# A change to a kernel

A Trainium2 kernel in raw Bass. Each change is traced through the code before it is run; then its result is given, and at the end why.

## The inputs

From the reference program:

~~~python
D_MODEL = 1024
BATCH = 1
SEQ = 512
DEPTH = 2
GRID_W = 64
Q_BLOCK = 128
ROPE_THETA = 10000.0
EPS = 1e-6
N_HEADS_A = 8
N_KV_A = 2
GROUP_A = N_HEADS_A // N_KV_A
HEAD_DIM_A = 64
WIDTH_A = N_HEADS_A * HEAD_DIM_A
N_HEADS_B = 8
Q_LORA = 384
KV_LORA = 256
QK_NOPE = 64
QK_ROPE = 32
V_DIM_B = 64
WIDTH_B = N_HEADS_B * V_DIM_B
IN_SIZES = (WIDTH_A, N_KV_A * HEAD_DIM_A, N_KV_A * HEAD_DIM_A, Q_LORA, KV_LORA, QK_ROPE, D_MODEL, D_MODEL)
IN_COLS = sum(IN_SIZES)
N_MOD = 6
N_EXPERTS = 16
N_GROUPS = 4
EXPERTS_PER_GROUP = N_EXPERTS // N_GROUPS
TOP_K = 2
D_EXPERT = 512
MOE_BLOCK = 128
kernel_name = "hybrid_gqa_mla_grouped_moe_encoder"
_drawn_inputs = setup_inputs
def setup_inputs(seed: int = 0) -> dict:
    key = jax.random.key(seed)
    ks = jax.random.split(key, 22)
    f32 = jnp.float32
    nrm = lambda k, shape, s: jax.random.normal(k, shape, f32) * s
    gain = lambda k, shape: 1.0 + 0.01 * jax.random.normal(k, shape, f32)
    return {
        "x": nrm(ks[0], (BATCH, SEQ, D_MODEL), 1.0),
        "c": nrm(ks[1], (BATCH, D_MODEL), 1.0),
        "w_ada": nrm(ks[2], (DEPTH, D_MODEL, N_MOD * D_MODEL), 0.5 * D_MODEL ** -0.5),
        "b_ada": nrm(ks[3], (DEPTH, N_MOD * D_MODEL), 0.01),
        "norm1": gain(ks[4], (DEPTH, D_MODEL)),
        "w_in": nrm(ks[5], (DEPTH, D_MODEL, IN_COLS), D_MODEL ** -0.5),
        "q_norm_a": gain(ks[6], (DEPTH, HEAD_DIM_A)),
        "k_norm_a": gain(ks[7], (DEPTH, HEAD_DIM_A)),
        "q_a_norm": gain(ks[8], (DEPTH, Q_LORA)),
        "kv_norm": gain(ks[9], (DEPTH, KV_LORA)),
        "w_q_b": nrm(ks[10], (DEPTH, Q_LORA, N_HEADS_B * (QK_NOPE + QK_ROPE)), Q_LORA ** -0.5),
        "w_kv_b": nrm(ks[11], (DEPTH, KV_LORA, N_HEADS_B * (QK_NOPE + V_DIM_B)), KV_LORA ** -0.5),
        "w_proj_a": nrm(ks[12], (DEPTH, WIDTH_A, D_MODEL), WIDTH_A ** -0.5),
        "w_proj_b": nrm(ks[13], (DEPTH, WIDTH_B, D_MODEL), WIDTH_B ** -0.5),
        "w_o": nrm(ks[14], (DEPTH, D_MODEL, D_MODEL), D_MODEL ** -0.5),
        "norm2": gain(ks[15], (DEPTH, D_MODEL)),
        "w_router": nrm(ks[16], (D_MODEL, N_EXPERTS), D_MODEL ** -0.5),
        "router_bias": nrm(ks[17], (N_EXPERTS,), 0.01),
        "w1": nrm(ks[18], (DEPTH, N_EXPERTS, D_MODEL, D_EXPERT), D_MODEL ** -0.5),
        "w3": nrm(ks[19], (DEPTH, N_EXPERTS, D_MODEL, D_EXPERT), D_MODEL ** -0.5),
        "w2": nrm(ks[20], (DEPTH, N_EXPERTS, D_EXPERT, D_MODEL), D_EXPERT ** -0.5),
        "norm_f": gain(ks[21], (D_MODEL,)),
    }
def setup_inputs(seed=0):
    import zlib
    import numpy as np
    out = dict(_drawn_inputs(seed))
    spreads = {}
    factors = {'norm1': 5.885,
     'q_norm_a': 8.0,
     'k_norm_a': 8.0,
     'q_a_norm': 8.0,
     'kv_norm': 8.0,
     'norm_f': 5.486}
    for name, (base, spread) in spreads.items():
        noise = np.random.default_rng([zlib.crc32(name.encode()), seed]).standard_normal(out[name].shape)
        drawn = base * np.exp(spread * noise) if base else spread * noise
        out[name] = __import__('jax').numpy.asarray(drawn.astype(out[name].dtype))
    for name, factor in factors.items():
        out[name] = (out[name] * factor).astype(out[name].dtype)
    return out
~~~

## The kernel

This version passes the check below. Parts that the changes do not touch are left out, as marked.

~~~python
from contextlib import ExitStack
import numpy as np
import concourse.bass as bass
from concourse import mybir
P = 128
D = 1024
SEQ = 512
NT = SEQ // P
NC = D // P
DEPTH = 2
NMOD = 6
GRID_W = 64
# ... lines 13 to 37 left out
PASSES = 11
# ... lines 39 to 61 left out
MOE_LOADS = ((0, 0, 0), (0, 1, 1), (0, 2, 2), (1, 0, 3), (1, 1, 4), (2, 0, 5), (3, 0, 6),
             (2, 1, 7), (3, 1, 0), (1, 2, 3), (4, 0, 1), (4, 1, 4), (2, 2, 5), (3, 2, 7),
             (5, 0, 2), (5, 1, 3), (4, 2, 6), (6, 0, 0), (7, 0, 5), (6, 1, 1), (7, 1, 2),
# ... lines 65 to 71 stand in the diff
AW = 2048
C_ID, C_UT, C_CA, C_SA, C_CB, C_SB, C_IO = 0, 128, 256, 384, 512, 576, 640
# ... lines 74 to 76 left out
def slot_loads(k):
    return sum(LOADS[j] for j in range(k % R, k + 1, R))
# ... lines 79 to 84 stand in the diff
    s = MOE_SLOT[j, m]
    n = [load for load in MOE_LOADS if load[2] == s].index((j, m, s)) + 1
    return n + (PRE[s] + sum(LOADS[s::R]) if s < R else 0)
def constants():
# ... lines 89 to 95 left out
    pos = np.arange(SEQ)
# ... lines 97 to 123 left out
def trunk(nc, x_in, c_in, w_ada, b_ada, norm1, w_in, q_norm_a, k_norm_a, q_a_norm, kv_norm, w_q_b,
# ... lines 125 to 132 left out
    ys_d = nc.dram_tensor("ys_d", [SEQ * 2, D], f32, kind="Internal").ap()
# ... lines 134 to 145 left out
    with ExitStack() as ctx:
        def sb(name, shape, dt=f32):
            return ctx.enter_context(nc.sbuf_tensor(name, shape, dt))
        def sem(name):
            return ctx.enter_context(nc.semaphore(name))
        ring = sb("ring", [P, R, 4096])
        x = sb("x", [P, NT, D])
        hT = sb("hT", [P, NC, SEQ])
# ... lines 154 to 156 left out
        reg_d = sb("reg_d", [P, 2560])
        vb = sb("vb", [P, NT, 4 * HD])
        reg_f = sb("reg_f", [P, 2048])
# ... lines 160 to 183 left out
        gw = sb("gw", [P, 2, NT])
# ... lines 185 to 187 left out
        idy = sb("idy", [P, 1], i32)
        ident = cst[:, C_ID:C_ID + P]
        utri_b = cst[:, C_UT:C_UT + P // 2].bitcast(b16)
        ones_b = cst[:, C_ON:C_ON + P // 2].bitcast(b16)
        iota_b = cst[:, C_IB:C_IB + P // 2].bitcast(b16)
# ... lines 193 to 198 left out
        cy = [r.rearrange("p (b k n) -> p b k n", b=2, k=2)[:, b] for r in (reg_a[:, :], reg_b[:, 0:4096]) for b in range(2)]
# ... lines 200 to 213 left out
        g1_row, g2_row, nf_row = (reg_c[:, k * D:(k + 1) * D] for k in range(3))
        qlT = reg_d[:, 0:1536].rearrange("p (c n) -> p c n", c=3)
        kvlT = reg_d[:, 1536:2560].rearrange("p (c n) -> p c n", c=2)
        ysb = reg_d[:, 0:2048].rearrange("p (b n) -> p b n", b=2)
        prob = reg_f[:, 0:2048].rearrange("p (b s n) -> p b s n", b=2, s=2)
# ... lines 219 to 221 left out
        sum_w = [r.rearrange("p (c n) -> p c n", c=4) for r in (ring[:, 5, 3584:4096], reg_d[:, 2048:2560], reg_b[:, 5120:5632])]
# ... lines 223 to 225 left out
        zsq = reg_f[:, 0:1280].rearrange("p (b n) -> p b n", b=2)
        rot = reg_f[:, 1280:1920].rearrange("p (b n) -> p b n", b=2)
        rot_b = reg_f[:, 0:512].rearrange("p (b n) -> p b n", b=2)
        sg_m = reg_f[:, :].rearrange("p (b g n) -> p b g n", b=2, g=2)
        nx_w = vb[:, :, :].rearrange("p t n -> p (t n)").rearrange("p (c n) -> p c n", c=NC)
        nx_acc = reg_d[:, 0:2048]
        wo_t = reg_f[:, 0:1024].rearrange("p (b n) -> p b n", b=2)
        sq_j = reg_f[:, 1024:2048]
        def rt(k):
            return reg_f[:, k * 64:(k + 1) * 64].rearrange("p (t e) -> p t e", t=NT)
        score, biased, oh1, oh2, r_b = (rt(k) for k in (0, 1, 2, 3, 5))
        ra_b = reg_f[:, 256:288].bitcast(b16)
        r_s = reg_f[:, 448:640]
        oh12 = reg_f[:, 128:256].rearrange("p (k n) -> p k n", k=2)
        oh_x = reg_f[:, 1536:1664].rearrange("p (k n) -> p k n", k=2)
        row_k = reg_f[:, 744:752]
        pass_k = reg_f[:, 752:760]
        chosen = reg_f[:, 768:768 + 16 * PASSES].bitcast(b16).rearrange("p (q w n) -> p q w n", q=2 * NT, w=4)
        chosen_x = reg_f[:, 768:1024].bitcast(b16).rearrange("p (q w n) -> p q w n", q=2 * NT, w=4)
        slot_of = reg_f[:, 1024:1536].bitcast(b16).rearrange("p (q n) -> p q n", n=P)
        beat, beat_g = (reg_f[:, at:at + 12 * n].rearrange("p (g e k) -> p g e k", e=EG, k=EG - 1) for at, n in ((1024, 4 * NT), (1216, NT)))
# ... lines 247 to 252 stand in the diff
        beyond = reg_f[:, 1024:1024 + 8 * (PASSES + 1)].rearrange("p (q n) -> p q n", n=PASSES + 1)
        in_pass = reg_f[:, 1152:1152 + 8 * PASSES].rearrange("p (q n) -> p q n", n=PASSES)
# ... lines 255 to 262 left out
        def slot(s, a, n):
            if s == R:
                return hT[:, :, :].rearrange("p c n -> p (c n)")[:, 0:a * n].rearrange("p (a n) -> p a n", a=a)
# ... lines 266 to 270 left out
            return ring[:, k % R, 0:3 * 384].rearrange("p (a n) -> p a n", a=3)
# ... lines 272 to 277 stand in the diff
            return bank[4 + k % 4]
# ... lines 279 to 302 left out
        x2 = sem("x_after_moe")
        x1 = sem("x_after_mixer")
        sq_s = sem("square_sums")
# ... lines 306 to 354 left out
        h1_r, h3_r = sem("h1_ready"), sem("h3_ready")
        sge_s = sem("h1_sigmoid")
# ... lines 357 to 362 stand in the diff
        ov_sl = sem("extra_slots_of_tokens")
# ... lines 364 to 373 left out
        ov_ye = sem("extra_out_read")
# ... lines 375 to 380 left out
        def wait(eng, s, value):
            eng.wait_ge(s, value)
            eng.sem_inc(ticks, 1)
        def extra_blocks(eng, blocks, tables, body, new_table=None):
            most = eng.value_load(flag_i[0:1, 0:1], min_val=0, max_val=SEQ)
            with eng.If(most > 0):
                with eng.Fori(0, eng.snap((most + (P - 1)) >> 7)) as b:
# ... lines 388 to 390 left out
                    with eng.Fori(0, E) as e:
                        n = eng.value_load(cnt_i[0:1, bass.ds(e, 1)], min_val=0, max_val=SEQ)
# ... lines 393 to 396 left out
        def _(sp):
            sp.dma_start(cond[:, 0, :], c_in[0].rearrange("(p c) -> p c", c=NC)).then_inc(cond_in, 16)
            def load_x(t):
                sp.dma_start(x[:, t, :], x_in[0, t * P:(t + 1) * P, :]).then_inc(x_in_s[min(t, 1)], 16)
# ... lines 401 to 410 left out
            def load(k, dst_shape, src):
                a, n = dst_shape
                sp.dma_start(slot(k % R, a, n), src).then_inc(w_rdy[k % R], 16)
# ... lines 414 to 423 left out
            for l in range(DEPTH):
# ... lines 425 to 479 left out
                def load_w2(j, e):
                    s = MOE_SLOT[j, 2]
                    sp.dma_start(slot(s, 4, D), w2_v[l * E + e]).then_inc(w_rdy[s], 16)
# ... lines 483 to 494 left out
                wait(sp, xg_s[0], l * (16 * gathers(0)) + 16)
# ... lines 496 to 504 left out
                wait(sp, h1_r, l * PASSES + 1)
                load_w3(3, rank[3])
                wait(sp, h1_r, l * PASSES + 1)
                load_w2(1, rank[1])
                rank[4] = expert_at(4)
                wait(sp, h3_r, l * PASSES + 1)
                load_w1(4, rank[4])
                wait(sp, h3_r, l * PASSES + 1)
                load_w3(4, rank[4])
                wait(sp, h1_r, l * PASSES + 2)
                load_w2(2, rank[2])
                wait(sp, h3_r, l * PASSES + 2)
                load_w2(3, rank[3])
                rank[5] = expert_at(5)
                wait(sp, y_r, (l * PASSES + 1) * 2)
                load_w1(5, rank[5])
                wait(sp, y_r, (l * PASSES + 1) * 2)
                load_w3(5, rank[5])
                wait(sp, h1_r, l * PASSES + 3)
                load_w2(4, rank[4])
                rank[6] = expert_at(6)
                wait(sp, h3_r, l * PASSES + 3)
                load_w1(6, rank[6])
                rank[7] = expert_at(7)
                wait(sp, y_r, (l * PASSES + 2) * 2)
                load_w1(7, rank[7])
                wait(sp, h1_r, l * PASSES + 4)
                load_w3(6, rank[6])
                wait(sp, h1_r, l * PASSES + 4)
                load_w3(7, rank[7])
                wait(sp, h3_r, l * PASSES + 4)
                load_w2(5, rank[5])
                rank[8] = expert_at(8)
                wait(sp, h3_r, l * PASSES + 4)
                load_w1(8, rank[8])
                wait(sp, y_r, (l * PASSES + 3) * 2)
                load_w3(8, rank[8])
                wait(sp, h1_r, l * PASSES + 5)
                load_w2(6, rank[6])
                wait(sp, h1_r, l * PASSES + 5)
                load_w2(7, rank[7])
                rank[9] = expert_at(9)
                wait(sp, h3_r, l * PASSES + 5)
                load_w1(9, rank[9])
                wait(sp, h3_r, l * PASSES + 5)
                load_w3(9, rank[9])
                wait(sp, y_r, (l * PASSES + 4) * 2)
                load_w2(8, rank[8])
                rank[10] = expert_at(10)
                wait(sp, y_r, (l * PASSES + 4) * 2)
                load_w1(10, rank[10])
                rank[11] = expert_at(11)
                wait(sp, h1_r, l * PASSES + 6)
                load_w1(11, rank[11])
                wait(sp, h3_r, l * PASSES + 6)
                load_w3(10, rank[10])
                wait(sp, y_r, (l * PASSES + 5) * 2)
                load_w3(11, rank[11])
                wait(sp, y_r, (l * PASSES + 5) * 2)
                load_w2(9, rank[9])
                rank[12] = expert_at(12)
                wait(sp, h1_r, l * PASSES + 7)
                load_w1(12, rank[12])
                wait(sp, h3_r, l * PASSES + 7)
                load_w3(12, rank[12])
                wait(sp, y_r, (l * PASSES + 6) * 2)
                load_w2(10, rank[10])
                wait(sp, h1_r, l * PASSES + 8)
                load_w2(11, rank[11])
                rank[13] = expert_at(13)
                wait(sp, h1_r, l * PASSES + 8)
                load_w1(13, rank[13])
                wait(sp, h3_r, l * PASSES + 8)
                load_w3(13, rank[13])
                wait(sp, h3_r, l * PASSES + 8)
                load_w2(12, rank[12])
                rank[14] = expert_at(14)
                wait(sp, y_r, (l * PASSES + 7) * 2)
                load_w1(14, rank[14])
                rank[15] = expert_at(15)
                wait(sp, h1_r, l * PASSES + 9)
                load_w1(15, rank[15])
                wait(sp, h3_r, l * PASSES + 9)
                load_w3(14, rank[14])
                wait(sp, y_r, (l * PASSES + 8) * 2)
                load_w3(15, rank[15])
                wait(sp, y_r, (l * PASSES + 8) * 2)
# ... lines 592 to 608 stand in the diff
                    sp.dma_start(slot(5, 4, D), w2_v[l * E + e]).then_inc(ov_w, 16)
# ... lines 610 to 619 stand in the diff
            wait(sp, out_st, 16 * NT)
        @block.gpsimd
        def _(pool):
# ... lines 623 to 626 left out
            for w, g in ((0, norm1), (1, norm2)):
                pool.dma_start(gain_n[:, w * DEPTH:(w + 1) * DEPTH, :], g.rearrange("l (p c) -> p l c", c=NC)).then_inc(c_in_s, 16)
# ... lines 629 to 631 left out
            pool.sem_inc(x2, 1)
            wait(pool, x_in_s[1], 16 * (NT - 1))
            pool.sem_inc(x2, NT - 1)
# ... lines 635 to 637 left out
            for l in range(DEPTH):
                wait(pool, x2, l * NT + NT)
# ... lines 640 to 643 left out
                if l < DEPTH - 1:
# ... lines 645 to 653 left out
                b11, b12 = hT[:, 0:4, 0:256], hT[:, 0:4, 256:512]
                b21, b22 = hT[:, 4:8, 0:256], hT[:, 4:8, 256:512]
                wait(pool, nat_r, l * 16 + 16)
                pool.tensor_tensor(tok_w[:, 0], b12, b11, ALU.subtract).then_inc(tw_s, 1)
                pool.tensor_tensor(b12, b22, b12, ALU.subtract).then_inc(tw_s, 1)
                wait(pool, tw_s, l * 4 + 2)
# ... lines 660 to 665 stand in the diff
                pool.dma_start(nf_row, norm_f.partition_broadcast(P)).then_inc(row_ld, 16)
# ... lines 667 to 670 left out
                def gather(p):
# ... lines 672 to 674 left out
                    pool.indirect_dma_start(xg[:, b, :], None, xn_d, bass.IndirectOffsetOnAxis(table[:, p:p + 1], 0),
                                            bounds_check=SEQ - 1, oob_is_err=False).then_inc(xg_s[b], 16)
                def scatter(p):
                    b = p % 2
                    wait(pool, y_e, (l * PASSES + p) * 2 + 2)
                    pool.indirect_dma_start(ys_d, bass.IndirectOffsetOnAxis(table[:, PASSES + p:PASSES + p + 1], 0), ysb[:, b, :], None,
                                            bounds_check=2 * SEQ - 1, oob_is_err=False).then_inc(ys_st[b], 16)
                wait(pool, tb_s, l * 2 + 1)
                wait(pool, x1, l * 8 + 8)
# ... lines 684 to 690 stand in the diff
                def body(e, n):
                    wait(pool, ov_free, n + 1)
                    pool.tensor_copy(idx[:, 0:1], table[:, bass.ds(e, 1)]).then_inc(ov_i, 1)
                    pool.tensor_copy(idy[:, 0:1], table[:, bass.ds(e + E, 1)]).then_inc(ov_i, 1)
                    wait(pool, ov_i, n * 2 + 2)
# ... lines 696 to 708 stand in the diff
                pool.sem_inc(ov_all, 1)
        @block.scalar
        def _(act):
# ... lines 712 to 726 left out
            def modulated(l, g0, t, scale, shift, chunks=2):
                for k in range(chunks):
                    act.wait_ge(tr_r, l * TR + (g0 + 2 * t + k + 1))
                    for c in range(4):
                        cc = 4 * k + c
                        ins = A(hT[:, cc, t * P:(t + 1) * P], bank[(g0 + k) % 2][:, c * P:(c + 1) * P], ACT.Identity,
                                scale=scale(cc), bias=shift(cc))
                    ins.then_inc(tr_e, 1)
            def evac(l, g, dst, **kw):
                act.wait_ge(tr_r, l * TR + (g + 1))
                A(dst, bank[g % 2][0:dst.shape[0], 0:SEQ], ACT.Identity, **kw).then_inc(tr_e, 1)
# ... lines 738 to 744 left out
            for l in range(DEPTH):
                warm_root(l + 1)
                for t in range(NT):
                    act.wait_ge(x2, l * NT + (t + 1))
# ... lines 749 to 753 left out
                for i, (at, n) in enumerate(Z_ITEMS):
# ... lines 755 to 761 left out
                        A(stz[:, :, 0:10], stz[:, :, 0:10], ACT.Sqrt).then_inc(zrt_s, 1)
# ... lines 763 to 769 stand in the diff
                        elif i == 0:
                            A(z[:, t, 0:512].rearrange("p (j s d) -> p s j d", s=2, j=4),
                              src[:, :].rearrange("p (s j d) -> p s j d", s=2, j=4), ACT.Copy).then_inc(z_e, 1)
                        else:
                            A(z[:, t, at:at + n], src[:, 0:n], ACT.Copy).then_inc(z_e, 1)
                        if i == 3:
# ... lines 776 to 780 left out
                            A(reg_f[:, 0:QL], z[:, t, Z_QL:Z_QL + QL], ACT.Square, accum_out=stz[:, t, 10:11])
                            A(reg_f[:, QL:QL + KVL], z[:, t, Z_KVL:Z_KVL + KVL], ACT.Square, accum_out=stz[:, t, 11:12]).then_inc(zl_s, 1)
# ... lines 783 to 809 left out
                for hf in range(2):
                    for g in range(2 * NT):
                        if hf == 0 and g == NT:
                            for k in range(2):
                                act.wait_ge(tr_r, l * TR + (TR_KR + 2))
                                A(kbT[HD:KD, 2 * k:2 * k + 2, :], bank[0][0:RD, :].unsqueeze(1).broadcast_to([RD, 2, SEQ]), ACT.Copy).then_inc(tr_e, 1)
                        act.wait_ge(nat_r, l * 16 + (hf * 8 + g + 1))
                        src = bank[4 + g % 2]
                        if g < NT:
                            A(qn[:, g, :, :], src[:, 0:384], ACT.Copy, scale=float(KD) ** -0.5).then_inc(nat_e, 1)
                        elif g < NT + 2:
                            h = 2 * (g - NT)
                            A(kbT[0:HD, h, :], src[0:HD, :], ACT.Copy)
                            A(kbT[0:HD, h + 1, :], src[HD:P, :], ACT.Copy).then_inc(nat_e, 1)
                        else:
                            t = 2 * (g - NT - 2)
                            A(vb[:, t:t + 2, :], src[:, :].rearrange("p (t n) -> p t n", t=2), ACT.Copy).then_inc(nat_e, 1)
# ... lines 827 to 860 left out
                A(reg_f[:, 0:64], bank[2][:, 0:64], ACT.Sigmoid).then_inc(sc_s, 1)
# ... lines 862 to 869 left out
                def expert(e, p, g, last=False):
                    act.wait_ge(h1_r, l * PASSES + e + 1)
# ... lines 872 to 894 left out
            warm_root(DEPTH + 1)
            for t in range(NT):
                act.wait_ge(x2, DEPTH * NT + t + 1)
                square(2 * DEPTH, t)
                root(2 * DEPTH, t)
        @block.vector
        def _(v):
            TT, TS, STT = v.tensor_tensor, v.tensor_scalar, v.scalar_tensor_tensor
# ... lines 903 to 913 left out
            def mean_square(base, t):
                v.wait_ge(sq_s, base * NT + (t + 1))
                TS(ssq[:, t:t + 1], ssq[:, t:t + 1], 1.0 / D, EPS, ALU.mult, ALU.add).then_inc(ms_s, 1)
            def scaled(base, t):
# ... lines 918 to 920 left out
                return TS(xn[:, t, :], x[:, t, :], rstd[:, t:t + 1], None, ALU.mult).then_inc(xn_s, 1)
# ... lines 922 to 933 stand in the diff
                v.drain()
# ... lines 935 to 937 left out
                TT(x1v, x1v, ta, ALU.subtract)
                return TT(x2v, x2v, tb, ALU.add)
            for l in range(DEPTH):
                v.tensor_copy(gain2[:, :], gain_n[:, bass.ds(l + DEPTH, 1), :].rearrange("p o c -> p (o c)"))
                v.tensor_copy(gain1[:, :], gain_n[:, bass.ds(l, 1), :].rearrange("p o c -> p (o c)"))
                if l > 0:
                    combine(l - 1, 0)
                for t in range(NT):
# ... lines 946 to 950 left out
                    if t == 0:
# ... lines 952 to 959 left out
                        STT(cur[:, 1, :], cur[:, 1, :], 1.0, gain1[:, :], ALU.add, ALU.mult).then_inc(cur_s, 1)
                    if t + 1 < NT:
# ... lines 962 to 968 stand in the diff
                v.drain()
                TS(stz[:, :, 0:10], stz[:, :, 0:10], 1.0 / HD, EPS, ALU.mult, ALU.add).then_inc(zms_s, 1)
                v.wait_ge(gl_s, l * 64 + 64)
                TS(gain_qk[:, 0, :], gain_qk[:, 0, :], float(HD) ** -0.5, None, ALU.mult)
# ... lines 973 to 987 left out
                TS(stz[:, :, 10:11], stz[:, :, 10:11], 1.0 / QL, EPS, ALU.mult, ALU.add)
                TS(stz[:, :, 11:12], stz[:, :, 11:12], 1.0 / KVL, EPS, ALU.mult, ALU.add).then_inc(zms_s, 1)
# ... lines 990 to 992 left out
                for t in range(NT):
                    TS(z[:, t, Z_QL:Z_QL + QL], z[:, t, Z_QL:Z_QL + QL], stz[:, t, 10:11], None, ALU.mult)
                    ins = TS(z[:, t, Z_KVL:Z_KVL + KVL], z[:, t, Z_KVL:Z_KVL + KVL], stz[:, t, 11:12], None, ALU.mult)
# ... lines 996 to 1006 left out
                def weight_sum(j, i):
# ... lines 1008 to 1023 left out
                    else:
                        TT(sum_w[2], wa[:, 4:8], sum_w[1], ALU.subtract).then_inc(sw_s, 1)
                def attend(u0, n, pairs):
                    for k in range(n + 3):
                        if 1 <= k < n + 1:
                            u = u0 + k - 1
                            for h in range(2):
# ... lines 1031 to 1034 left out
                                TS(prob[:, u % 2, h, :], prob[:, u % 2, h, :], linv[:, at:at + 1], None, ALU.mult).then_inc(pn_s, 1)
# ... lines 1036 to 1059 left out
                STT(cur[:, 3, :], cur[:, 3, :], 1.0, gain2[:, :], ALU.add, ALU.mult).then_inc(cur2_s, 1)
                def next_sum(q):
                    if l < DEPTH - 1:
                        dst = nx_acc[:, q * P:(q + 1) * P]
# ... lines 1064 to 1097 left out
                for k in range(8):
# ... lines 1099 to 1104 left out
                    if n == 1:
                        if t == NT - 1:
# ... lines 1107 to 1110 left out
                            TS(ssq[:, t:t + 1], ssq[:, t:t + 1], 1.0 / D, ssq_h[:, 0:1], ALU.mult, ALU.add).then_inc(ms_s, 1)
# ... lines 1112 to 1152 left out
                STT(ra_b.rearrange("p (g e) -> p g e", e=EG), won, float(EG - 1),
                    either.rearrange("p (g e) -> p g e", e=EG), ALU.is_equal, ALU.mult).then_inc(oh_s, 1)
# ... lines 1155 to 1161 left out
                STT(key, count, float(E), cst[:, C_KE:C_KE + E], ALU.mult, ALU.add)
# ... lines 1163 to 1168 left out
                TT(rank_oh, r_s[:, 80:80 + RANKED].unsqueeze(2).broadcast_to([P, RANKED, RANKED]),
                   cst[:, C_IO:C_IO + RANKED].unsqueeze(1).broadcast_to([P, RANKED, RANKED]), ALU.is_equal)
# ... lines 1171 to 1184 left out
                STT(r_b, biased, float(2 * P * PASSES), r_b, ALU.mult, ALU.add)
                v.drain()
                rb_k = reg_f[:, 320:384].unsqueeze(1).broadcast_to([P, 2, NT * E])
# ... lines 1188 to 1194 left out
                v.tensor_reduce(pass_k, beyond[:, :, 1:PASSES + 1], X, ALU.add)
# ... lines 1196 to 1201 stand in the diff
                def slots_of_token(at, q):
                    return TS(slot_of[:, q, :], iota_b, at[:, q:q + 1], None, ALU.is_equal)
                def take_table(n, tokens_done, rows_done):
                    ins = TS(table[:, 0:n], bank[2][:, 0:n], float(SEQ), float(SEQ - 1), ALU.add, ALU.min)
                    if tokens_done is not None:
                        ins.then_inc(tokens_done, 1)
                    TS(table[:, n:2 * n], bank[2][:, n:2 * n], float(NONE), None, ALU.add).then_inc(rows_done, 1)
                for q in range(2 * NT):
                    slots_of_token(pass_k, q).then_inc(ds_s, 1)
# ... lines 1211 to 1214 left out
                v.tensor_reduce(gw[:, 0, :], r_b, X, ALU.add)
# ... lines 1216 to 1218 left out
                v.tensor_reduce(gw[:, 1, :], r_b, X, ALU.add)
                v.drain()
                TT(r_s[:, 52:56], gw[:, 0, :], gw[:, 1, :], ALU.add)
# ... lines 1222 to 1224 left out
                for k in range(2):
                    TT(gw[:, k, :], gw[:, k, :], r_s[:, 56:60], ALU.mult)
                if l < DEPTH - 1:
                    v.wait_ge(nb_s, l * 16 + 16)
# ... lines 1229 to 1234 stand in the diff
                TT(oh_x, oh12, rb_k, ALU.mult)
                TS(key, key, 0.0, None, ALU.max)
# ... lines 1237 to 1241 left out
                TS(row_k, row_k, float(P), None, ALU.add)
                v.tensor_copy(flag_i[:, :], r_s[0:1, 160:161]).then_inc(fl_s, 1)
                def hidden(at):
# ... lines 1245 to 1247 left out
                    v.wait_ge(h3_r, at + 1)
                    TT(u_s, bank[5][:, :], u_s, ALU.mult).then_inc(u_s_s, 1)
                def put_out(f, p):
                    for n in range(2):
                        v.wait_ge(y_r, (l * PASSES + f) * 2 + (n + 1))
# ... lines 1253 to 1263 stand in the diff
                    TT(u_s, bank[4][:, :], sg_e, ALU.mult)
                    v.drain()
                    v.wait_ge(ov_h, n * 2 + 2)
                    TT(u_s, bank[5][:, :], u_s, ALU.mult).then_inc(ov_u, 1)
# ... lines 1268 to 1277 stand in the diff
                    for w in range(4):
# ... lines 1279 to 1284 left out
                    take_table(E, None, ov_tb)
# ... lines 1286 to 1293 stand in the diff
                    v.wait_ge(rt_s, 2 * DEPTH * NT + (u + 1))
                    v.reciprocal(rstd[:, u:u + 1], ssq[:, u:u + 1])
                    v.drain()
                    STT(xn[:, u, :], x[:, u, :], rstd[:, u:u + 1], nf_row, ALU.mult, ALU.mult).then_inc(out_s, 1)
        @block.tensor
        def _(pe):
# ... lines 1300 to 1304 left out
            def columns():
                for c in range(NC):
                    for h in range(2):
                        ins = pe.matmul(bank[4][h * 64:(h + 1) * 64, c:2 * NC:NC], mod_q[:, c:512:NC], ident[:, 32 * h:P:64],
                                        start=True, stop=True)
                ins.then_inc(col_r, 1)
            def ada_product(w, i, bk=0, half=None):
                for cc in range(2):
# ... lines 1313 to 1315 left out
                    for q in range(4):
# ... lines 1317 to 1322 stand in the diff
                ada_product(slot(r, 2, AW), r, 5).then_inc(ada_ps, 1)
            pe.wait_ge(c_in_s, 16 * 5)
            for l in range(DEPTH):
                def weights(k):
                    pe.wait_ge(w_rdy[k % R], l * (16 * slot_total(k % R)) + 16 * (PRE[k % R] + slot_loads(k)))
                def transposes(g, srcs, rows=P):
                    if g >= 2:
                        pe.wait_ge(tr_e, l * TR + (g - 1))
                    for t, src in enumerate(srcs):
                        ins = pe.transpose(bank[g % 2][0:rows, t * P:(t + 1) * P], src, ident)
                    ins.then_inc(tr_r, 1)
                def norm_transposes(g0, n0, t):
                    pe.wait_ge(xn_s, l * 2 * NT + (n0 + t + 1))
# ... lines 1336 to 1342 stand in the diff
                    pe.wait_ge(ada_ev, 1)
                    columns()
                for i, (at, n) in enumerate(Z_ITEMS):
                    weights(i)
# ... lines 1347 to 1352 stand in the diff
                            if i == 0 and c == 5 and t + 1 < NT:
# ... lines 1354 to 1360 stand in the diff
                for j in range(4):
# ... lines 1362 to 1373 left out
                def heads_product(hf, g):
# ... lines 1375 to 1382 left out
                    dst = bank[4 + g % 2]
                    if g < NT:
                        for c in range(3):
                            ins = pe.matmul(dst[:, 0:384], qlT[:, c, g * P:(g + 1) * P], q_w[:, c, :], start=c == 0, stop=c == 2)
                    elif g < NT + 2:
                        h = 2 * (g - NT)
                        for c in range(2):
                            ins = pe.matmul(dst[:, :], kv_w[:, 0, c, h * HD:(h + 2) * HD], kvlT[:, c, :], start=c == 0, stop=c == 1)
                    else:
                        for n in range(2):
                            t = 2 * (g - NT - 2) + n
                            for c in range(2):
                                ins = pe.matmul(dst[:, n * 256:(n + 1) * 256], kvlT[:, c, t * P:(t + 1) * P], kv_w[:, 1, c, :],
# ... lines 1396 to 1593 left out
                def hidden_transposes(b):
                    for c in range(4):
                        ins = pe.transpose(bank[b][:, c * P:(c + 1) * P], u_s[:, c * P:(c + 1) * P], ident)
# ... lines 1597 to 1607 left out
                def down_tiles(p):
                    for j in places(p):
                        loaded(j, 2)
                    for h in range(2):
# ... lines 1612 to 1615 left out
                        ins.then_inc(y_r, 1)
                pe.wait_ge(xg_s[0], l * (16 * gathers(0)) + 16)
                token_transposes(l * TR + TR_X0, 0, 0)
                for p in range(PASSES):
                    g = l * TR + (TR_X0 + 2 + 3 * p)
                    pe.wait_ge(tr_e, g - 1)
                    for m, done in ((0, h1_r), (1, h3_r)):
# ... lines 1623 to 1627 left out
                            ins = up_tiles(p, m, 4 + m, c)
                        ins.then_inc(done, 1)
# ... lines 1630 to 1635 stand in the diff
                            pe.wait_ge(y_e, (l * PASSES + p - 1) * 2)
                        down_tiles(p - 1)
# ... lines 1638 to 1644 left out
                def body(e, n):
# ... lines 1646 to 1648 left out
                    for k in range(2):
                        for c in range(4):
                            ins = pe.transpose(bank[k][:, c * P:(c + 1) * P], xv[:, 4 * k + c, :], ident)
# ... lines 1652 to 1659 left out
                wait(pe, fl_s, l + 1)
                def new_table(n, m):
# ... lines 1662 to 1667 stand in the diff
    names = ["x", "c", "w_ada", "b_ada", "norm1", "w_in", "q_norm_a", "k_norm_a", "q_a_norm", "kv_norm",
             "w_q_b", "w_kv_b", "w_proj_a", "w_proj_b", "w_o", "norm2", "w_router", "router_bias",
# ... lines 1670 to 1674 left out
    out = nc.dram_tensor("out_0", (1, SEQ, D), mybir.dt.float32, kind="ExternalOutput").ap()
# ... lines 1676 to 1678 left out
~~~

## The check

Each version is built for the chip and then run in the instruction-level simulator with its race detector on. The run must end, and the outputs must be finite and agree with the reference within bounds. A version can fail by a data race, a semaphore race, a deadlock, NaN or inf, wrong values, a read of memory that it has not written, or a refusal by the build. The simulator fills memory that was never written with NaN and refuses most reads of bytes that still belong to an earlier tile.

## Change 1, to the kernel above

~~~diff
--- before.py
+++ after.py
@@ -65,7 +65,7 @@
              (5, 2, 3), (8, 0, 4), (8, 1, 7), (6, 2, 0), (7, 2, 5), (9, 0, 1), (9, 1, 2),
              (8, 2, 3), (10, 0, 6), (11, 0, 4), (10, 1, 7), (11, 1, 0), (9, 2, 5), (12, 0, 1),
              (12, 1, 2), (10, 2, 3), (11, 2, 4), (13, 0, 6), (13, 1, 0), (12, 2, 7), (14, 0, 5),
-             (15, 0, 1), (14, 1, 2), (15, 1, 3), (13, 2, 4), (14, 2, 6), (15, 2, 7))
+             (15, 0, 1), (14, 1, 2), (15, 1, 3), (13, 2, 4), (14, 2, 6), (15, 2, 5))
 MOE_SLOT = {(j, m): s for j, m, s in MOE_LOADS}
 TR_N1, TR_QK, TR_LAT, TR_KR, TR_N2, TR_X0 = 0, 8, 13, 18, 28, 36
 TR_MLA = (20, 24)
@@ -79,6 +79,10 @@
 PRE = [1 if s < ADA_PRE else 0 for s in range(R)]
 def gathers(b):
     return (PASSES + 1 - b) // 2
+def scatters(b):
+    return (PASSES - b) // 2
+def z_bank(k):
+    return 2 + (k + 2) % 4
 def slot_total(s):
     return (sum(LOADS[s::R]) if s < R else 0) + sum(1 for load in MOE_LOADS if load[2] == s)
 def moe_loads(j, m):
@@ -247,6 +251,10 @@
         wins, wins_g, pair_g = reg_f[:, 1280:1344], reg_f[:, 1344:1360], reg_f[:, 1360:1376]
         first_two = reg_f[:, 1408:1536].rearrange("p (k n) -> p k n", k=2)
         either = reg_f[:, 1536:1600]
+        last_in = reg_f[:, 760:768]
+        last_w = reg_f[:, 736:744]
+        last_a = reg_f[:, 1024:1536].rearrange("p (t n) -> p t n", t=NT)
+        last_b = last_t = reg_f[:, 1536:2048].rearrange("p (t n) -> p t n", t=NT)
         more = order_p = reg_f[:, 1024:1024 + RANKED * RANKED].rearrange("p (e r) -> p e r", e=RANKED)
         rank_oh = reg_f[:, 1280:1280 + RANKED * RANKED].rearrange("p (e r) -> p e r", e=RANKED)
         lim_p = reg_f[:, 1536:1536 + 2 * RANKED * RANKED].rearrange("p (m e r) -> p m e r", m=2, e=RANKED)
@@ -272,6 +280,8 @@
         def heads_kv(k):
             return ring[:, k % R, 3 * 384:3 * 384 + 2 * 512].rearrange("p (m a n) -> p m a n", m=2, a=2)
         bank = [ctx.enter_context(nc.psum_tensor(f"bank{k}", [P, 512], f32)) for k in range(8)]
+        def last_bank(layer, t):
+            return ((6, 2, 6, 6) if layer < DEPTH - 1 else (6, 2, 4, 0))[t]
         def branch_bank(j, q):
             return bank[((2, 3), (7, 1))[j % 2][q]]
         def wo_bank(k):
@@ -357,6 +367,10 @@
         u_s_s = sem("expert_hidden")
         y_r, y_e = sem("expert_out_ready"), sem("expert_out_read")
         ys_st = [sem(f"expert_out_stored{k}") for k in range(2)]
+        ys_i = sem("expert_out_cleared")
+        wa_s = sem("last_pass_weights_ready")
+        wt_r, wt_s = sem("last_pass_weights_transposed"), sem("last_pass_weights_copied")
+        lp_r = sem("last_pass_added_up")
         cg_s = [sem(f"token_outputs_loaded{t}") for t in range(NT)]
         ov_free = sem("extra_block_done")
         ov_w = sem("extra_weights_loaded")
@@ -592,17 +606,17 @@
                 load_w2(13, rank[13])
                 wait(sp, h1_r, l * PASSES + 10)
                 load_w2(14, rank[14])
-                wait(sp, y_r, (l * PASSES + 9) * 2)
-                load_w2(15, rank[15])
                 if l < DEPTH - 1:
                     wait(sp, h3_r, l * PASSES + 10)
                     load_z(l + 1, 0)
-                    wait(sp, h1_r, l * PASSES + 11)
+                wait(sp, h1_r, l * PASSES + 11)
+                load_w2(15, rank[15])
+                if l < DEPTH - 1:
                     load_z(l + 1, 1)
                     wait(sp, h3_r, l * PASSES + 11)
                     load_z(l + 1, 2)
-                wait(sp, y_r, (l * PASSES + PASSES) * 2)
                 def body(e, n):
+                    wait(sp, y_r, (l * PASSES + PASSES) * 2)
                     wait(sp, ov_free, n + 1)
                     sp.dma_start(slot(3, NC, F), w1_v[l * E + e]).then_inc(ov_w, 16)
                     sp.dma_start(slot(4, NC, F), w3_v[l * E + e]).then_inc(ov_w, 16)
@@ -610,10 +624,12 @@
                 wait(sp, fl_s, l + 1)
                 extra_blocks(sp, n_ov, n_tab, body)
                 for b in range(2):
-                    wait(sp, ys_st[b], (l + 1) * (16 * gathers(b)))
+                    wait(sp, ys_st[b], (l + 1) * (16 * scatters(b)))
                 wait(sp, ov_all, l + 1)
+                wait(sp, h3_r, l * PASSES + PASSES)
                 for t in range(NT):
                     sp.dma_start(cy[t].rearrange("p k n -> p (k n)"), ys_d.rearrange("(t p k) n -> t p (k n)", p=P, k=2)[t]).then_inc(cg_s[t], 16)
+                wait(sp, y_r, (l * PASSES + PASSES) * 2)
             for t in range(NT):
                 wait(sp, out_s, t + 1)
                 sp.dma_start(out[0, t * P:(t + 1) * P, :], xn[:, t, :]).then_inc(out_st, 16)
@@ -660,6 +676,9 @@
                 pool.tensor_tensor(tok_w[:, 1], b22, tok_w[:, 0], ALU.subtract).then_inc(tw_s, 1)
                 wait(pool, tw_s, l * 4 + 3)
                 pool.tensor_tensor(tok_w[:, 2], b21, tok_w[:, 1], ALU.subtract).then_inc(tw_s, 1)
+                if l == 0:
+                    for k in range(2):
+                        pool.dma_start(ys_d[k * SEQ:(k + 1) * SEQ, :], x_in[0]).then_inc(ys_i, 16)
                 wait(pool, o_e, l * UNITS + UNITS)
                 pool.dma_start(g1_row, mod_d[l, 2 * D:3 * D].partition_broadcast(P)).then_inc(row_ld, 16)
                 pool.dma_start(g2_row, mod_d[l, 5 * D:6 * D].partition_broadcast(P)).then_inc(row_ld, 16)
@@ -684,7 +703,8 @@
                 for p in range(3):
                     gather(p)
                 wait(pool, tb_s, l * 2 + 2)
-                for p in range(PASSES):
+                wait(pool, ys_i, 32)
+                for p in range(PASSES - 1):
                     if p + 3 < PASSES:
                         gather(p + 3)
                     scatter(p)
@@ -696,13 +716,13 @@
                     pool.indirect_dma_start(xg[:, 0, :], None, xn_d, bass.IndirectOffsetOnAxis(idx[:, 0:1], 0),
                                             bounds_check=SEQ - 1, oob_is_err=False).then_inc(ov_x, 16)
                     wait(pool, ov_ye, n * 2 + 2)
-                    pool.indirect_dma_start(ys_d, bass.IndirectOffsetOnAxis(idy[:, 0:1], 0), ysb[:, 0, :], None,
+                    pool.indirect_dma_start(ys_d, bass.IndirectOffsetOnAxis(idy[:, 0:1], 0), ysb[:, 1, :], None,
                                             bounds_check=2 * SEQ - 1, oob_is_err=False).then_inc(ov_st, 16)
                     wait(pool, ov_st, n * 16 + 16)
                     pool.sem_inc(ov_free, 1)
                 def new_table(n, m):
                     for b in range(2):
-                        wait(pool, ys_st[b], (l + 1) * (16 * gathers(b)))
+                        wait(pool, ys_st[b], (l + 1) * (16 * scatters(b)))
                     wait(pool, ov_tb, m + 1)
                 wait(pool, fl_s, l + 1)
                 extra_blocks(pool, n_ov, n_tab, body, new_table)
@@ -763,7 +783,7 @@
                     for t in range(NT):
                         k = i * NT + t
                         act.wait_ge(z_r, l * 16 + (k + 1))
-                        src = bank[2 + k % 4]
+                        src = bank[z_bank(k)]
                         if i == 1:
                             A(va[:, t, :], src[:, P:2 * P], ACT.Copy)
                             A(z[:, t, at:at + P], src[:, 0:P], ACT.Copy).then_inc(z_e, 1)
@@ -922,12 +942,18 @@
             def combine_first(layer, t):
                 v.wait_ge(cg_s[t], layer * 16 + 16)
                 STT(x[:, t, :], cy[t][:, 0, :], gw[:, 0, t:t + 1], x[:, t, :], ALU.mult, ALU.add)
-            def combine_second(t):
-                v.drain()
-                STT(x[:, t, :], cy[t][:, 1, :], gw[:, 1, t:t + 1], x[:, t, :], ALU.mult, ALU.add).then_inc(x2, 1)
+            def combine_second(layer, t):
+                v.drain()
+                STT(x[:, t, :], cy[t][:, 1, :], gw[:, 1, t:t + 1], x[:, t, :], ALU.mult, ALU.add)
+                v.drain()
+                for h in range(2):
+                    cols = slice(h * 512, (h + 1) * 512)
+                    v.wait_ge(lp_r, (layer * NT + t) * 2 + h + 1)
+                    ins = TT(x[:, t, cols], bank[last_bank(layer, t) + h][:, :], x[:, t, cols], ALU.add)
+                ins.then_inc(x2, 1)
             def combine(layer, t):
                 combine_first(layer, t)
-                combine_second(t)
+                combine_second(layer, t)
             def rotate(x1v, x2v, cos, sin, ta, tb):
                 TT(ta, x2v, sin, ALU.mult)
                 TT(tb, x1v, sin, ALU.mult)
@@ -962,7 +988,7 @@
                         if l > 0:
                             if t == 0:
                                 combine_first(l - 1, 1)
-                            combine_second(t + 1)
+                            combine_second(l - 1, t + 1)
                 for t in range(NT):
                     v.wait_ge(zsq_s, l * NT + (t + 1))
                     v.tensor_reduce(stz[:, t, 0:10], zsq[:, t % 2, :].rearrange("p (h n) -> p h n", n=HD), X, ALU.add).then_inc(zst_s, 1)
@@ -1196,6 +1222,7 @@
                 TT(in_pass, beyond[:, :, 0:PASSES], beyond[:, :, 1:PASSES + 1], ALU.subtract)
                 v.drain()
                 STT(pass_k, pass_k, -float(P), row_k, ALU.mult, ALU.add)
+                v.tensor_copy(last_in, in_pass[:, :, PASSES - 1])
                 TT(chosen, in_pass.unsqueeze(2).broadcast_to([P, 2 * NT, 4, PASSES]),
                    cst[:, C_TR:C_TR + 8 * NT].rearrange("p (q w) -> p q w", w=4).unsqueeze(3).broadcast_to([P, 2 * NT, 4, PASSES]), ALU.mult)
                 v.drain()
@@ -1229,6 +1256,15 @@
                     v.wait_ge(nm_r, l + 1)
                     TT(mod_c[:, :, :].rearrange("p m c -> p (m c)"), bank[7][:, 0:2 * NC],
                        bias_c[:, :, :].rearrange("p m c -> p (m c)"), ALU.add)
+                v.drain()
+                gq = gw[:, :, :].rearrange("p k t -> p (k t)")
+                TT(last_w, gq, last_in, ALU.mult)
+                v.drain()
+                TT(gq, gq, last_w, ALU.subtract)
+                for q in range(2 * NT):
+                    TS((last_a, last_b)[q // NT][:, q % NT, :], iota_b, pass_k[:, q:q + 1], last_w[:, q:q + 1], ALU.is_equal, ALU.mult)
+                v.drain()
+                TT(last_a, last_a, last_b, ALU.add).then_inc(wa_s, 1)
                 TT(r_b, rank, lim[:, 1:2, :].broadcast_to([P, NT, E]), ALU.subtract)
                 TT(key, count, lim[:, 1, :], ALU.subtract)
                 v.drain()
@@ -1253,11 +1289,14 @@
                         cols = slice(n * 512, (n + 1) * 512)
                         TT(ysb[:, p, cols], bank[6 + n][:, :], g2_row[:, cols], ALU.mult).then_inc(y_e, 1)
                 for e in range(PASSES + 1):
+                    if e == 3:
+                        v.wait_ge(wt_r, l + 1)
+                        v.tensor_copy(last_t, bank[2][:, :].rearrange("p (t n) -> p t n", t=NT)).then_inc(wt_s, 1)
                     if e < PASSES:
                         hidden(l * PASSES + e)
                     if e >= 1:
                         if e >= 3:
-                            v.wait_ge(ys_st[(e - 1) % 2], l * (16 * gathers((e - 1) % 2)) + 16 * ((e - 1) // 2))
+                            v.wait_ge(ys_st[(e - 1) % 2], l * (16 * scatters((e - 1) % 2)) + 16 * ((e - 1) // 2))
                         put_out(e - 1, (e - 1) % 2)
                 def body(e, n):
                     v.wait_ge(ov_g, n + 1)
@@ -1268,10 +1307,10 @@
                     for h in range(2):
                         v.wait_ge(ov_y, n * 2 + (h + 1))
                         cols = slice(h * 512, (h + 1) * 512)
-                        TT(ysb[:, 0, cols], bank[6 + h][:, :], g2_row[:, cols], ALU.mult).then_inc(ov_ye, 1)
+                        TT(ysb[:, 1, cols], bank[6 + h][:, :], g2_row[:, cols], ALU.mult).then_inc(ov_ye, 1)
                 def new_table(n, m):
                     for b in range(2):
-                        v.wait_ge(ys_st[b], (l + 1) * (16 * gathers(b)))
+                        v.wait_ge(ys_st[b], (l + 1) * (16 * scatters(b)))
                     v.wait_ge(ov_free, n + 1)
                     TS(row_k, row_k, -float(P), None, ALU.add)
                     ohs = oh12.rearrange("p k (t e) -> p (k t) e", e=E)
@@ -1286,8 +1325,16 @@
                 wait(v, fl_s, l + 1)
                 extra_blocks(v, n_ov, n_tab, body, new_table)
             for t in range(NT + 1):
-                if t < NT:
+                if t == 0:
                     combine(DEPTH - 1, t)
+                elif t < NT:
+                    v.wait_ge(cg_s[t], DEPTH * 16)
+                    for h in range(2):
+                        cols = slice(h * 512, (h + 1) * 512)
+                        v.wait_ge(lp_r, ((DEPTH - 1) * NT + t) * 2 + h + 1)
+                        STT(x[:, t, cols], cy[t][:, 0, cols], gw[:, 0, t:t + 1], bank[last_bank(DEPTH - 1, t) + h][:, :], ALU.mult, ALU.add)
+                    v.drain()
+                    STT(x[:, t, :], cy[t][:, 1, :], gw[:, 1, t:t + 1], x[:, t, :], ALU.mult, ALU.add).then_inc(x2, 1)
                 if t:
                     u = t - 1
                     mean_square(2 * DEPTH, u)
@@ -1317,6 +1364,18 @@
                         ins = pe.matmul(bank[bk][32 * q:32 * q + 1, :], cond[:, 0, c:c + 1], w[:, cc, q * 512:(q + 1) * 512],
                                         start=c == 0, stop=c == NC - 1)
                 return ins
+            def last_pass(layer, t):
+                if t == 0:
+                    pe.wait_ge(wt_s, layer + 1)
+                elif layer < DEPTH - 1 and t >= 2:
+                    pe.wait_ge(x2, (layer + 1) * NT + (1 if t == 2 else 3))
+                for h in range(2):
+                    cols = slice(h * 512, (h + 1) * 512)
+                    own = layer == DEPTH - 1 and t > 0
+                    dst = bank[last_bank(layer, t) + h][:, :]
+                    if own:
+                        pe.matmul(dst, ident, x[:, t, cols], start=True, stop=False)
+                    pe.matmul(dst, last_t[:, t, :], ysb[:, 0, cols], start=not own, stop=True).then_inc(lp_r, 1)
             pe.wait_ge(clr_s, 1)
             for r in range(ADA_PRE - 1):
                 pe.wait_ge(w_rdy[r], 16)
@@ -1336,7 +1395,12 @@
                     xv = xn[:, t, :].rearrange("p (q c) -> p c q", c=NC)
                     for k in range(2):
                         transposes(g0 + 2 * t + k, [xv[:, 4 * k + c, :] for c in range(4)])
+                if l > 0:
+                    last_pass(l - 1, 0)
+                    last_pass(l - 1, 1)
                 norm_transposes(TR_N1, 0, 0)
+                if l > 0:
+                    last_pass(l - 1, 2)
                 if l < 1:
                     pe.wait_ge(w_rdy[ADA_PRE - 1], 16)
                     ada_product(slot(ADA_PRE - 1, 2, AW), ADA_PRE - 1, 5, ah_s).then_inc(ada_ps, 1)
@@ -1347,6 +1411,8 @@
                     w = slot(i, NC, n)
                     for t in range(NT):
                         k = i * NT + t
+                        if l > 0 and k == 2:
+                            last_pass(l - 1, 3)
                         if k >= 4:
                             pe.wait_ge(z_e, l * 16 + (k - 3))
                         for c in range(NC):
@@ -1354,7 +1420,7 @@
                                 norm_transposes(TR_N1, 0, t + 1)
                             if i == 0 and c % 4 == 0:
                                 pe.wait_ge(tr_e, l * TR + (TR_N1 + 2 * t + c // 4 + 1))
-                            ins = pe.matmul(bank[2 + k % 4][:, 0:n], hT[:, c, t * P:(t + 1) * P], w[:, c, :],
+                            ins = pe.matmul(bank[z_bank(k)][:, 0:n], hT[:, c, t * P:(t + 1) * P], w[:, c, :],
                                             start=c == 0, stop=c == NC - 1)
                         ins.then_inc(z_r, 1)
                 pe.wait_ge(qk_s, l * 4 + 4)
@@ -1630,6 +1696,11 @@
                     if p + 1 < PASSES:
                         pe.wait_ge(xg_s[(p + 1) % 2], l * (16 * gathers((p + 1) % 2)) + 16 * ((p + 1) // 2 + 1))
                         token_transposes(g, p % 2, (p + 1) % 2)
+                    if p == 1:
+                        pe.wait_ge(wa_s, l + 1)
+                        for t in range(NT):
+                            ins = pe.transpose(bank[2][:, t * P:(t + 1) * P], last_a[:, t, :], ident)
+                        ins.then_inc(wt_r, 1)
                     if p >= 1:
                         pe.wait_ge(tr_e, g)
                         if p >= 2:
@@ -1662,6 +1733,8 @@
                     pe.wait_ge(ov_sl, m + 1)
                     slot_table(E, chosen_x, None, ov_tp)
                 extra_blocks(pe, n_ov, n_tab, body, new_table)
+            for t in range(NT):
+                last_pass(DEPTH - 1, t)
 def kernel(**inputs):
     import concourse.bacc as bacc
     from concourse.bass_utils import run_bass_kernel_spmd
~~~

### Trace

1. Hunks in order.
   - `MOE_LOADS`: rank 15's w2 goes to slot 5, not 7.
   - Helpers `scatters`, `z_bank`.
   - New `reg_f` views: `last_in` 760:768, `last_w` 736:744, `last_a` 1024:1536, `last_b`/`last_t` 1536:2048.
   - `last_bank`; semaphores `ys_i`, `wa_s`, `wt_r`, `wt_s`, `lp_r`.
   - sp: later w2 load, `y_r` wait moved, earlier `cy` load behind `h3_r`.
   - pool: fills `ys_d` from `x_in`, scatters ten passes, extra blocks use `ysb[:, 1]`.
   - act: z banks rotated.
   - vector: combine adds PSUM, weight tables built, `last_t` copied at e == 3, final loop rewritten.
   - PE: `last_pass`, four transposes into bank 2 at p == 1.

2. Scatter counts. `scatters(0)` = 11//2 = 5 and `scatters(1)` = 10//2 = 5. Passes 0 to 9 give five per parity. At e = 3, layer 0, slot 0 waits 16·1, so pass 0 is stored. At e = 11 it waits 16·5 = 80, so pass 8 is stored before pass 10 overwrites `ysb[:, 0]`. In layer 1 the base is 80. sp and pool wait 80 and 160. The counts agree.

3. Rows of `ys_d` that pass 10 no longer writes: can `cy` hold NaN? Pool copies 512 rows twice from `x_in`, and `wait(pool, ys_i, 32)` precedes the first scatter. Their weight is `gq - last_w`, with `last_w = gq * last_in`; for a 0/1 flag that gives exactly 0. Zero times finite data is harmless. Layer 1 sees layer 0's finite rows.

4. The table algebra. `last_in` and `gw` both run as q = k·NT + t. `last_a[token, t, slot]` is the weight where `pass_k` equals the slot. Transposed, `last_t[slot, t, token]` is `lhsT` with K = slot, and `rhs` is `ysb[:, 0, cols]` with 512 columns, one bank. Pass 10 has parity 0, so `ysb[:, 0]` is the right buffer. Unfilled slots gather row SEQ-1 through `ALU.min`, so they are finite and get weight 0. `g2_row` is already in `ysb`. The values are right.

5. Same-engine reads in the new vector block: `v.drain()` stands before `last_w`, after it, and before the add into `last_a`. `oh_x` (1536:1664) is written after that add by the same engine. `slot_of` shares 1024:1536 with `last_a`; PE's reads end before `take_table` consumes bank 2, although its wait line is left out. The other occupants of 736:744 are also partly left out.

6. Bank 2 at p == 1: PE waits `wa_s`, which follows the vector engine's table reads. The copy waits `wt_r`, and `last_pass` waits `wt_s`. Could this deadlock? The vector engine sets `wa_s` before `hidden(0)` and waits `wt_r` only at e == 3, when p == 1 lies behind it. No cycle.

7. Slot 5 for rank 15. Its previous load is (14, 0, 5), a w1 that PE reads in an up product. The new load waits `h1_r` = l·11 + 11, after the last w1 product. PE issues `down_tiles(9)` at p == 10 after h1 and h3, and `down_tiles(10)` later, so no use of rank 15's w2 is needed before that wait. `moe_loads` and `slot_total` derive from the list: slot 5 gains one and slot 7 loses one.

8. Early `cy` load. It waits all ten scatters and `h3_r` of pass 10, but may overlap `down_tiles(10)`. Can rank 12's w2 in slot 7 still be read there? The passing code reloaded slot 7 after nine passes of `y_r`, so no later pass reads rank 12. Ranks 13, 14 and 15 sit in slots 4, 6 (w2), and 5. The views for slots 6 and above and the hidden buffers are partly left out, so their distance from `reg_a`/`reg_b` cannot be fully shown. Extra blocks still wait `y_r` inside `body`.

9. `last_pass(0, 0)` in layer 1: who orders `ysb[:, 0]` of pass 10 and the vector engine's reads of banks 6 and 7? The printed `last_pass` waits only `wt_s`. A PE wait on the last `y_e` would have to be in the left-out tail after `down_tiles(p - 1)`, just ahead of the extra blocks, which write banks 6 and 7 again. Neither presence nor absence is printed.

10. Layer 1 banks: t = 0 uses 6/7, t = 1 uses 2/3, t = 2 and t = 3 use 6/7. t = 2 waits x2 ≥ 4 + 1, when tile 0 has been read. t = 3 waits 4 + 3. `z_bank` gives 4, 5, 2, 3 for k = 0 to 3; bank 2 is first written at k = 2, after `last_pass(0, 3)` waited x2 ≥ 7, so tile 1's banks are read. At the end k = 12 to 15 use 4, 5, 2, 3; ACT reads through the same function, and `z_e` keeps distance four.

11. Cycle check for those waits. Vector: tile 0 needs lp 0; in loop t = 0 it adds tile 1; in t = 1 tile 2, giving x2 = 7; in t = 2 tile 3. PE: lp 0, lp 1, norm transposes 0, lp 2 (x2 ≥ 5), k = 0 with norm transposes 1, k = 1 with norm transposes 2, lp 3 (x2 ≥ 7), then norm transposes 3. Each wait is met by earlier work. `lp_r` counts 2 per tile, 8 per layer, as awaited.

12. Lifetime of `last_t` (1536:2048) into the next layer. `rot` reaches 1920 but is written after all four z tiles, hence after lp 3. `zsq` ends at 1280. `sq_j` is 1024:2048: if the left-out `square` writes it when x2 rises, it would overwrite tiles that PE still reads. The body of `square` is left out, so this stays open. `ysb[:, 0]` is free of `qlT` until after the z phase.

13. Final layer: banks 6/7, 2/3, 4/5, 0/1 are distinct. For t > 0 an identity matmul with `start=True` puts x in PSUM and the second adds. The Trainium skill's PSUM page has the first matmul of a group clear the bits and later ones accumulate, and this matches. Each vector instruction has at most one PSUM input. For t > 0 x is overwritten only after `lp_r`.

14. Weighing: every printed count, bank and wait closes. The riskiest new access is PE's late read of `last_t` and `ysb[:, 0]`. Printed `wt_s`, `x2` and the `z_r` order close most of it; `square`'s scratch and a PE `y_e` wait rest on unseen lines. A fault there would be a data race. The forecast is a pass with that reservation.

Verdict before the run: it passes the check (chance of passing: 62 in 100).

### Result

The version failed with a data race.

~~~text
RaceCondition: Single-core race (core 0)
WRITE(reg_f) without proper synchronization with prior op READ(reg_f) which is PE instruction #2190, but this WRITE is only synchronized with PE instructions through #2188.
Prior Instruction I-9215 :  PE Matmult out=[dt.float32@bank3_set:[[512, 128], [1, 512]]] in=[dt.float32@reg_d_set+512:[[2560, 128], [1, 512]], dt.float32@reg_f_set+1664:[[2048, 128], [1, 128]]] start_tensor_calc=True stop_tensor_calc=True tile_size=(128, 128) tile_position=(0, 0)  update:S[last_pass_added_up]++1
Current Instruction I-2634 : ACT Activation wait:S[x_after_moe]>=5 out=[dt.float32@reg_f_set+1024:[[2048, 128], [1, 1024]], dt.float32@ssq_set:[[4, 128], [1, 1]]] in=[dt.float32@x_set:[[4096, 128], [1, 1024]], 0, 1, 0] func=ActivationFunctionType.Square  update:S[square_sums]++1
~~~

## Trying a fix

Step 12 found it. PE #2190, I-9215, is the second matmul of `last_pass(0, 1)`: it reads `last_t[:, 1, :]` at `reg_f` 1664. ACT's I-2634 squares at `x2` >= 5 over 1024:2048, ordered only through #2188. `last_t` needs columns outside `sq_j`, in both layers.

~~~diff
--- before.py
+++ after.py
@@ -255,5 +255,6 @@
         last_w = reg_f[:, 736:744]
         last_a = reg_f[:, 1024:1536].rearrange("p (t n) -> p t n", t=NT)
-        last_b = last_t = reg_f[:, 1536:2048].rearrange("p (t n) -> p t n", t=NT)
+        last_b = reg_f[:, 1536:2048].rearrange("p (t n) -> p t n", t=NT)
+        last_t = reg_f[:, 0:512].rearrange("p (t n) -> p t n", t=NT)
         more = order_p = reg_f[:, 1024:1024 + RANKED * RANKED].rearrange("p (e r) -> p e r", e=RANKED)
         rank_oh = reg_f[:, 1280:1280 + RANKED * RANKED].rearrange("p (e r) -> p e r", e=RANKED)
@@ -1292,5 +1293,5 @@
                     if e == 3:
                         v.wait_ge(wt_r, l + 1)
-                        v.tensor_copy(last_t, bank[2][:, :].rearrange("p (t n) -> p t n", t=NT)).then_inc(wt_s, 1)
+                        v.tensor_copy(last_b, bank[2][:, :].rearrange("p (t n) -> p t n", t=NT))
                     if e < PASSES:
                         hidden(l * PASSES + e)
@@ -1325,4 +1326,6 @@
                 wait(v, fl_s, l + 1)
                 extra_blocks(v, n_ov, n_tab, body, new_table)
+                v.drain()
+                v.tensor_copy(last_t, last_b).then_inc(wt_s, 1)
             for t in range(NT + 1):
                 if t == 0:
~~~

The weights stay in 1536:2048 through the passes and extra blocks, then move to 0:512, where the routing tables are dead and `sq_j` does not reach. The later `wt_s` also puts the last `put_out` before `last_pass`. `zsq` overlaps 0:512, but it needs the k heads of item 1, so its ACT write likely waits for `z_r` after `last_pass(0, 3)`. Unprinted users of 0:512 are the main risk; a pass is likelier than not. Chance of passing: 80 in 100.

The patched version passed the check.

The run confirms that `last_t` outside `sq_j` clears the race and that the check passes. This is a cure, in simulation only: the patched version was not run on a chip. That nothing in the left-out lines needs `reg_f` columns 0 to 511, and when `zsq` is written, was guessed; the run raised nothing there. The change stays whole. The price is a drain, a second copy and a `wt_s` raised only after the extra blocks.

## Why change 1 failed

The deciding rule is that a write into shared scratch must be ordered after every read still due there, and a semaphore value orders only what its incrementer had done or waited for. It comes from the message and the code; the Trainium skill's overview page calls unsynchronised access to one memory a real hazard. Before the change the same square and wait stood, but there was no `last_pass` with reads of those columns still due.

A chip would be harmed (not run). `last_pass(l - 1, 2)` follows `norm_transposes(TR_N1, 0, 0)`, whose `xn` needs tile 0's square sum, so tile 2's weights are read after squares replaced them.

The trace in hindsight. Step 12 left the place open, and step 14 then forecast a pass. Step 14 was wrong that every printed wait closes, and that `wt_s`, `x2` and the `z_r` order close most of the late read of `last_t`: none of them orders ACT's square after the reads for tiles 1 to 3. Step 4's "The values are right" holds only while `last_t` keeps its weights. The printed lines gave strong evidence: `sq_j = reg_f[:, 1024:2048]` covers the whole of the old `last_t`, and `act.wait_ge(x2, l * NT + (t + 1))` gives the release value. Step 11 already held the order: x2 reaches 5 with only lp 0 awaited, and lp 2 comes after norm transposes 0, hence after the square. It was used for deadlock only.

That order also rules out a wait in front of the square for all of `last_pass`: lp 2 needs the square first, so the two would deadlock. Moving the weights avoids this.

Step 13 checked the final layer's banks but not `last_t`: `square(2 * DEPTH, t)` starts after tile 0, while `last_pass(DEPTH - 1, t)` for later tiles has no matching order (not run; the patched version removes it too).

Step 9's doubt is partly met by the patched version: `wt_s` now rises after the last `put_out`, so `last_pass` is ordered behind its write of `ysb[:, 0]` and its reads of banks 6 and 7. The order between those reads and the extra blocks is not touched, and the simulator raised nothing on it.

To carry over. When a change adds a read of a scratch view or moves one later, list every other view of those columns and check that what each later writer waits for covers the last such read, not just the first tile's.
